# A change to a kernel

A Trainium2 kernel in Tile for eight cores. Each change is traced through the code before it is run; then its result is given, and at the end why.

## The inputs

From the reference program:

~~~python
D_MODEL = 1024
BATCH = 1
SEQ = 256
DEPTH = 1
DN_HEADS = 4
DN_HEAD_DIM = 128
DN_WIDTH = DN_HEADS * DN_HEAD_DIM
DN_CONV = 4
DN_CHUNK = 64
MB_HEADS = 8
MB_HEAD_DIM = 64
MB_WIDTH = MB_HEADS * MB_HEAD_DIM
MB_BLOCK = 256
MB_TOPK = 3
MB_QCHUNK = 32
N_BRANCH = 2
IN_COLS = 4 * DN_WIDTH + 2 * DN_HEADS + 4 * MB_WIDTH + N_BRANCH * D_MODEL
NORM_EPS = 1e-6
kernel_name = 'hybrid_deltanet_moba_gated_block'
_drawn_inputs = setup_float32
def setup_float32(seed: int = 0) -> dict:
    key = jax.random.key(0)
    ks = jax.random.split(key, 16)
    nrm = jax.random.normal
    d = D_MODEL
    dt = jnp.exp(jax.random.uniform(ks[9], (DEPTH, DN_HEADS), minval=np.log(1e-3), maxval=np.log(1e-1)))
    return {
        'x': nrm(ks[0], (BATCH, SEQ, d), jnp.float32),
        'c': nrm(ks[1], (BATCH, d), jnp.float32),
        'w_ada': nrm(ks[2], (DEPTH, d, 3 * d), jnp.float32) * (0.5 * d ** -0.5),
        'b_ada': nrm(ks[3], (DEPTH, 3 * d), jnp.float32) * 0.1,
        'g_pre': 1.0 + 0.02 * nrm(ks[4], (DEPTH, d), jnp.float32),
        'g_post': 1.0 + 0.02 * nrm(ks[5], (DEPTH, d), jnp.float32),
        'w_in': nrm(ks[6], (DEPTH, d, IN_COLS), jnp.float32) * d ** -0.5,
        'conv_w': nrm(ks[7], (DEPTH, DN_CONV, 3 * DN_WIDTH), jnp.float32) * DN_CONV ** -0.5,
        'a_log': jnp.log(jax.random.uniform(ks[8], (DEPTH, DN_HEADS), minval=1.0, maxval=16.0)),
        'dt_bias': dt + jnp.log(-jnp.expm1(-dt)),
        'dn_norm_g': 1.0 + 0.02 * nrm(ks[10], (DEPTH, DN_HEAD_DIM), jnp.float32),
        'w_proj_dn': nrm(ks[11], (DEPTH, DN_WIDTH, d), jnp.float32) * DN_WIDTH ** -0.5,
        'w_proj_mb': nrm(ks[12], (DEPTH, MB_WIDTH, d), jnp.float32) * MB_WIDTH ** -0.5,
        'w_out': nrm(ks[13], (DEPTH, d, d), jnp.float32) * d ** -0.5,
    }
def setup_float32(seed=0):
    import zlib
    import numpy as np
    out = dict(_drawn_inputs(seed))
    spreads = {}
    factors = {'g_pre': 5.577, 'g_post': 60.422, 'dn_norm_g': 27.069}
    for name, (base, spread) in spreads.items():
        noise = np.random.default_rng([zlib.crc32(name.encode()), seed]).standard_normal(out[name].shape)
        drawn = base * np.exp(spread * noise) if base else spread * noise
        out[name] = jnp.asarray(drawn.astype(out[name].dtype))
    for name, factor in factors.items():
        out[name] = (out[name] * factor).astype(out[name].dtype)
    return out
def setup_inputs():
    return {k: jnp.asarray(v).astype(jnp.bfloat16) for k, v in setup_float32(0).items()}
~~~

## The kernel

This version passes the check below. Lines that stand in the diff are not repeated here, as marked.

~~~python
import math
import numpy as np
import ml_dtypes
from concourse import mybir
import concourse.bass as bass
ALL8 = ("core_a", "core_b", "hbm")
AF = mybir.ActivationFunctionType
OP = mybir.AluOpType
AX = mybir.AxisListType
ET = mybir.EngineType
BF = mybir.dt.bfloat16
F16 = mybir.dt.float16
F32 = mybir.dt.float32
EPS = 1e-6
NEG = -1e30
def input_shard_spec():
    return {"w_ada": (None, ALL8, None), "c": (None, ALL8)}
def _const_pack():
    p = np.arange(128)
    P, F = p[:, None], p[None, :]
    ident = np.eye(128)
    mi = np.where(P > F, NEG, 0.0)
    m16s = ((P // 16) == (F // 16)) & (F > P)
    moff = (P // 16) < (F // 16)
    blk = (P % 32) == (F % 32)
    sel = np.zeros((128, 2, 128))
    for b in range(2):
        for j in range(4):
            sel[2 * j + b, b, 32 * j:32 * j + 32] = 1.0
    return np.concatenate([ident, mi, m16s, moff, blk, sel.reshape(128, 256)], axis=1).astype(ml_dtypes.bfloat16)
def _core_pack():
    t = np.zeros((8, 8, 2), np.float32)
    for c in range(8):
# ... lines 34 to 40 stand in the diff
def kernel(tc, ins, outs):
    nc = tc.nc
    cpk = nc.inline_tensor(_const_pack(), name="cpk")
    cpc = nc.inline_tensor(_core_pack(), name="cpc")
    with tc.sbuf_pool(name="sb", bufs=1) as sb, tc.psum_pool(name="ps", bufs=8) as pp, \
            tc.manual_schedule(engines={ET.PE, ET.Activation, ET.DVE, ET.SP}):
        _body(tc, nc, ins, outs, cpk, cpc, sb, pp)
def _body(tc, nc, ins, outs, cpk, cpc, sb, pp):
# ... lines 49 to 55 stand in the diff
        return sb.tile(shape, dt, name=name)
    def mm(o, l, r, start=True, stop=True, **kw):
        PE.matmul(o, lhsT=l, rhs=r, start=start, stop=stop, **kw)
    def ts(o, i, s1, s2=None, op0=OP.mult, op1=None, eng=None):
        kw = {} if op1 is None else {"op1": op1}
        (eng or V).tensor_scalar(out=o, in0=i, scalar1=s1, scalar2=s2, op0=op0, **kw)
    def tt(o, a, b, op, eng=None):
        (eng or V).tensor_tensor(out=o, in0=a, in1=b, op=op)
    stt = V.scalar_tensor_tensor
    act = A.activation
    def bcast(dst, src, stream, rearrange=None, repeat=None, **kx):
        with tc.collective(replica_groups=G, shared_outs=[dst], sems=1, stream=stream) as cc:
            kw = {"rearrange": rearrange} if rearrange else {"repeat": repeat}
            inc = cc.remote_dma_broadcast_einops(dst, src, remote_sem=cc.sems[0], **kw, **kx)
# ... lines 70 to 128 stand in the diff
    c1h = float(np.float32(np.asarray(c1, ml_dtypes.bfloat16)))
    epsr = T([128, 2, 128], BF, "epsr")
    V.memset(epsr[:, 0, :], c1h)
    V.memset(epsr[:, 1, :], c1 - c1h)
    epst = T([128, 1], F32, "epst")
    V.memset(epst[:], EPS)
    epso = T([128, 1], F32, "epso")
# ... lines 136 to 184 stand in the diff
                k = 2 * k2 + kk
                mm(px[:, kk, 128 * t:128 * t + 128], xt[:, t, 128 * k:128 * k + 128], dgr[:, t, :])
        if k2 % 2 == 0:
# ... lines 188 to 224 stand in the diff
    for k in (1, 4, 7):
# ... lines 226 to 319 stand in the diff
    V.reciprocal(sj[:], den[:])
    Y = T([128, 2, 128], F16, "Y")
    NT = T([128, 2, 128], F16, "NT")
# ... lines 323 to 346 stand in the diff
        for t in range(2):
            mm(p[:, t, :], l[:, t, :], r[:, t, :], start=start, stop=stop)
    pX = ps([128, 2, 128], F16)
    for t in range(2):
        PE.transpose(pX[:, t, :], Y[:, t, :], ident16[:])
    X = pair("X")
    A.copy(X[:], pX[:])
# ... lines 354 to 443 stand in the diff
    Ft4 = pair("Ft4")
# ... lines 445 to 450 stand in the diff
    ZK3 = T([128, 2, 128], BF, "ZK3")
    tt(ZK3[:], ZK2[:], pZ[:], OP.add)
    rs = T([128, 2], F32, "rs")
# ... lines 454 to 509 stand in the diff
    tt(msz[:], ms2[:], mzs[:], OP.mult)
    pOm = ps([64, 256])
    mm(pOm[:], vn[:, 0, :], PT[:, 0:256], stop=False)
# ... lines 513 to 518 stand in the diff
    for b in (1, 0):
        pmg = ps([128, 256])
        for k in range(8):
            mm(pmg[:], wmg[:, k, b, :], hT[:, k, :], start=(k == 0), stop=(k == 7))
        ge, gl, gg = T([128, 256], F32, f"ge{b}"), T([128, 256], F32, f"gl{b}"), T([128, 256], F32, f"gg{b}")
        act(ge[:], pmg[:], AF.Exp, scale=-1.0)
        act(gl[:], ge[:], AF.Ln, bias=1.0)
# ... lines 526 to 569 stand in the diff
    bcast(mxr[:], mmx[:], "mx", rearrange="R p S r -> S p R r")
    pWo = ps([128, 256])
    for k in range(8):
        for j2 in range(4):
            mm(pWo[32 * j2:32 * j2 + 32, :], mxr[:, k, :], wo[:, k, 256 * j2:256 * j2 + 256],
               start=(k == 0), stop=(k == 7), tile_position=(0, 32 * j2))
    fsq = T([128, 256], BF, "fsq")
    fss = T([128, 1], F32, "fss")
    act(fsq[:], pWo[:], AF.Square, accum_out=fss[:])
    pfs = ps([128, 1])
    mm(pfs[:], blkf[:], fss[:])
    fln = T([128, 1], F32, "fln")
    act(fln[:], pfs[:], AF.Ln, bias=epst[:], scale=1.0 / 1024)
    fr = T([128, 1], F32, "fr")
    act(fr[:], fln[:], AF.Exp, scale=-0.5)
    gf = T([128, 256], F32, "gf")
    tt(gf[:], pWo[:], GP[:], OP.mult)
    fo = T([128, 256], BF, "fo")
    stt(fo[:], gf[:], fr[:], xo[:], OP.mult, OP.add)
    fin = T([32, 8, 4, 256], BF, "fin")
    bcast(fin[:], fo[:], "fo", repeat="R (j r) f -> S r R j f", sizes={"j": 4})
    SP.dma_start(out=out[0].rearrange("(s r) f -> r s f", s=8), in_=fin[:].rearrange("r s j f -> r s (j f)"))
~~~

## The check

Each version is built for the chip and then run in the instruction-level simulator with its race detector on. The run must end, and the outputs must be finite and agree with the reference within bounds. A version can fail by a data race, a semaphore race, a deadlock, NaN or inf, wrong values, a read of memory that it has not written, or a refusal by the build. The simulator fills memory that was never written with NaN and refuses most reads of bytes that still belong to an earlier tile. Tile gives a tile its slot at its first write; tiles of one tag take their slots in the order in which the code first writes them, while other ready work may be reordered; a deadlock over slots is found when the kernel is built.

## Change 1, to the kernel above

~~~diff
--- before.py
+++ after.py
@@ -34,7 +34,7 @@
         for tap in range(4):
             for b in range(2):
                 row = b * 4 + tap
-                ident_blk = (c % 2 == 1) and b == 1
+                ident_blk = (c % 2 == 1) and b == 0
                 t[c, row, 0] = 0.0 if ident_blk else 1.0
                 t[c, row, 1] = (1.0 if tap == 3 else 0.0) if ident_blk else 0.0
     return t
@@ -49,7 +49,6 @@
     G = [list(range(8))]
     out = outs[0]
     V, A, PE, PL, SP = nc.vector, nc.scalar, nc.tensor, nc.gpsimd, nc.sync
-    A.preload_act_table_set("natural_log_exp_and_others")
     def ps(shape, dt=F32):
         return pp.tile(shape, dt, name="ps", tag="ps")
     def T(shape, dt, name):
@@ -70,59 +69,60 @@
             cc.wait_inc(cc.sems[0], inc, acquire=[dst])
             return cc
     win = ins["w_in"][0]
+    wz = T([128, 512], BF, "wz")
+    V.memset(wz[:], 0.0)
     xt = T([128, 2, 1024], BF, "xt")
     SP.dma_start(out=xt[:, 0, :], in_=ins["x"][0, 0:128, :])
     A.dma_start(out=xt[:, 1, :], in_=ins["x"][0, 128:256, :])
+    cb = T([128, 7 * 128], BF, "cb")
+    SP.dma_start(out=cb[:, 0:256], in_=cpk[:, 0:256])
     cc_ = T([128, 1], BF, "cc_")
-    SP.dma_start(out=cc_[:], in_=ins["c"][0].rearrange("(p o) -> p o", o=1))
-    psp = SP.partition_id()
-    pte = PE.partition_id()
-    pve = V.partition_id()
-    wabs = T([128, 8], BF, "wabs")
-    A.dma_start(out=wabs[:], in_=ins["w_in"][0][bass.ds(A.partition_id() * 128, 128), 2048:2056])
-    cb = T([128, 7 * 128], BF, "cb")
-    SP.dma_start(out=cb[:], in_=cpk[:, :])
+    A.dma_start(out=cc_[:], in_=ins["c"][0].rearrange("(p o) -> p o", o=1))
     wada = T([128, 3072], BF, "wada")
     for h in range(2):
         SP.dma_start(out=wada[:, 1024 * h:1024 * h + 1024], in_=ins["w_ada"][0, :, 1024 * h:1024 * h + 1024])
+    psp = SP.partition_id()
+    wabs = T([128, 8], BF, "wabs")
+    A.dma_start(out=wabs[:], in_=win[bass.ds(A.partition_id() * 128, 128), 2048:2056])
+    A.preload_act_table_set("natural_log_exp_and_others")
+    wdn = T([128, 8, 2, 128], BF, "wdn")
+    hsp = (psp // 2) * 128
+    off1 = (psp % 2) * 512 + hsp + 512
+    off = ((psp % 2) * 1536 + hsp, off1)
     vr = T([128, 128], BF, "vr")
-    SP.dma_start(out=vr[0:24, :], in_=ins["b_ada"][0].rearrange("(k p) -> k p", p=128))
-    SP.dma_start(out=vr[24:32, :], in_=ins["g_pre"][0].rearrange("(k p) -> k p", p=128))
-    wdn = T([128, 8, 2, 128], BF, "wdn")
-    dnoff = (psp % 2) * 1024 + (psp // 2) * 128
+    cvr = T([8, 128], BF, "cvr")
+    cpt = T([8, 2], F32, "cpt")
     for h in range(2):
         for b in (1, 0):
             SP.dma_start(out=wdn[:, 4 * h:4 * h + 4, b, :],
-                         in_=win[512 * h:512 * h + 512, bass.ds(dnoff + 512 * b, 128)].rearrange("(k p) c -> p k c", p=128))
-        if h == 0:
-            cvr = T([8, 128], BF, "cvr")
-            SP.dma_start(out=cvr[0:4, :], in_=ins["conv_w"][0][:, bass.ds(dnoff, 128)])
-            SP.dma_start(out=cvr[4:8, :], in_=ins["conv_w"][0][:, bass.ds((psp // 2) * 128 + 512, 128)])
-            cpt = T([8, 2], F32, "cpt")
-            SP.dma_start(out=cpt[:], in_=cpc[bass.ds(psp, 1), :, :].rearrange("o r c -> (o r) c"))
-            ald = T([128, 2, 4], BF, "ald")
-            SP.dma_start(out=ald[:, 0, :], in_=ins["a_log"][0:1, :].to_broadcast([128, 4]))
-            SP.dma_start(out=ald[:, 1, :], in_=ins["dt_bias"][0:1, :].to_broadcast([128, 4]))
+                         in_=win[512 * h:512 * h + 512, bass.ds(off[b], 128)].rearrange("(k p) c -> p k c", p=128))
+            if h == 0 and b == 1:
+                SP.dma_start(out=cvr[0:4, :], in_=ins["conv_w"][0][:, bass.ds(hsp, 128)])
+                SP.dma_start(out=cvr[4:8, :], in_=ins["conv_w"][0][:, bass.ds(off1, 128)])
+                SP.dma_start(out=cpt[:], in_=cpc[bass.ds(psp, 1), :, :].rearrange("o r c -> (o r) c"))
+            if h == 0 and b == 0:
+                SP.dma_start(out=vr[0:24, :], in_=ins["b_ada"][0].rearrange("(k p) -> k p", p=128))
+                SP.dma_start(out=vr[24:32, :], in_=ins["g_pre"][0].rearrange("(k p) -> k p", p=128))
+    ald = T([128, 2, 4], BF, "ald")
+    SP.dma_start(out=ald[:, 0, :], in_=ins["a_log"][0:1, :].to_broadcast([128, 4]))
+    SP.dma_start(out=ald[:, 1, :], in_=ins["dt_bias"][0:1, :].to_broadcast([128, 4]))
     wmb = T([128, 8, 256], BF, "wmb")
     SP.dma_start(out=wmb[:], in_=win[:, bass.ds(psp * 256 + 2056, 256)].rearrange("(k p) c -> p k c", p=128))
+    SP.dma_start(out=cb[:, 256:896], in_=cpk[:, 256:896])
     SP.dma_start(out=vr[32:40, :], in_=ins["g_post"][0].rearrange("(k p) -> k p", p=128))
     SP.dma_start(out=vr[64:65, :], in_=ins["dn_norm_g"][0:1, :])
     SP.dma_start(out=wada[:, 2048:3072], in_=ins["w_ada"][0, :, 2048:3072])
     wmg = T([128, 8, 2, 128], BF, "wmg")
-    for b in range(2):
+    for b in (1, 0):
         SP.dma_start(out=wmg[:, :, b, :],
                      in_=win[:, bass.ds(psp * 128 + 4104 + 1024 * b, 128)].rearrange("(k p) c -> p k c", p=128))
+    wpm = T([64, 8, 128], BF, "wpm")
+    wpd = T([128, 4, 128], BF, "wpd")
     xo = T([128, 256], BF, "xo")
-    for j in range(4):
-        SP.dma_start(out=xo[32 * j:32 * j + 32, :], in_=ins["x"][0, bass.ds(psp * 32, 32), 256 * j:256 * j + 256])
     ident, mi, m16s_b, moff_b, blk_b = (cb[:, 128 * i:128 * i + 128] for i in range(5))
     selb = cb[0:8, 640:896]
     onesb = T([128, 128], BF, "onesb")
     V.memset(onesb[:], 1.0)
-    wz = T([128, 512], BF, "wz")
-    V.memset(wz[:], 0.0)
-    onesf = T([128, 128], F32, "onesf")
-    V.memset(onesf[:], 1.0)
     meanb = T([128, 128], BF, "meanb")
     V.memset(meanb[:], 1.0 / 128)
     c1 = 128.0 * EPS
@@ -136,49 +136,49 @@
     V.memset(epso[:], EPS + 128.0 * EPS * EPS)
     xp = T([128, 2, 259], BF, "xp")
     V.memset(xp[:, :, 0:3], 0.0)
+    pte = PE.partition_id()
+    pve = V.partition_id()
+    hv = pve // 2
     pdum = ps([128, 512])
-    for _ in range(7):
-        mm(pdum[:], wz[:, 0:128], wz[:])
-    ec = T([128, 1], F32, "ec")
-    act(ec[:], cc_[:], AF.Exp, scale=-1.0)
+    def dummy(n, w=512):
+        for _ in range(n):
+            mm(pdum[:, 0:w], wz[:, 0:128], wz[:, 0:w])
+    dummy(9)
     xsq = T([128, 2, 1024], BF, "xsq")
     xss = T([128, 2], F32, "xss")
     act(xsq[:, 0, :], xt[:, 0, :], AF.Square, accum_out=xss[:, 0:1])
+    stt(xsq[:, 1, :], xt[:, 1, :], 1.0, xt[:, 1, :], OP.mult, OP.mult, accum_out=xss[:, 1:2])
+    ec = T([128, 1], F32, "ec")
+    act(ec[:], cc_[:], AF.Exp, scale=-1.0)
+    xln = T([128, 2], F32, "xln")
+    act(xln[:], xss[:], AF.Ln, bias=epst[:], scale=1.0 / 1024)
+    xr_ = T([128, 2], F32, "xr_")
+    act(xr_[:], xln[:], AF.Exp, scale=-0.5)
     rc = T([128, 1], F32, "rc")
     ts(rc[:], ec[:], 1.0, op0=OP.add)
     rc2 = T([128, 1], F32, "rc2")
     V.reciprocal(rc2[:], rc[:])
     cs = T([128, 1], BF, "cs")
     tt(cs[:], rc2[:], cc_[:], OP.mult)
-    stt(xsq[:, 1, :], xt[:, 1, :], 1.0, xt[:, 1, :], OP.mult, OP.mult, accum_out=xss[:, 1:2])
-    xln = T([128, 2], F32, "xln")
-    act(xln[:], xss[:], AF.Ln, bias=epst[:], scale=1.0 / 1024)
-    xr_ = T([128, 2], F32, "xr_")
-    act(xr_[:], xln[:], AF.Exp, scale=-0.5)
-    identf = T([128, 128], F32, "identf")
-    PL.tensor_copy(identf[:], ident)
+    dgr = T([128, 2, 128], BF, "dgr")
+    for t in range(2):
+        ts(dgr[:, t, :], ident, xr_[:, t:t + 1])
     ident16 = T([128, 128], F16, "ident16")
     PL.tensor_copy(ident16[:], ident)
-    m16s = T([128, 128], F16, "m16s")
-    PL.tensor_copy(m16s[:], m16s_b)
-    moff = T([128, 128], F16, "moff")
-    PL.tensor_copy(moff[:], moff_b)
     trif = T([128, 128], F32, "trif")
-    ts(trif[:], mi, -1.0, op0=OP.is_gt)
-    dgr = T([128, 2, 128], BF, "dgr")
-    for t in range(2):
-        ts(dgr[:, t, :], ident, xr_[:, t:t + 1])
+    ts(trif[:], mi, -1.0, op0=OP.is_gt, eng=PL)
+    ntri = T([128, 128], F32, "ntri")
+    ts(ntri[:], mi, -1.0, -1.0, OP.is_gt, OP.mult, eng=PL)
+    suf = T([128, 128], F32, "suf")
+    ts(suf[:], mi, -1.0, op0=OP.is_lt, eng=PL)
     wabx = T([128, 8, 8], BF, "wabx")
     bcast(wabx[:], wabs[:], "wab", repeat="R p f -> S p R f")
     pa = ps([128, 16])
-    for b in range(16):
-        mm(pa[:, b:b + 1], wada[:, 128 * b:128 * b + 128], cs[:])
-    mine = T([128, 16], F32, "mine")
-    V.tensor_copy(mine[:], pa[:])
-    every = T([128, 8, 16], F32, "every")
-    bcast(every[:], mine[:], "e0", repeat="R p f -> S p R f")
     xnT = T([128, 8, 256], BF, "xnT")
-    for k2 in range(4):
+    def ada(lo, hi):
+        for b in range(lo, hi):
+            mm(pa[:, b:b + 1], wada[:, 128 * b:128 * b + 128], cs[:])
+    def xtr(k2):
         px = ps([128, 2, 256])
         for kk in range(2):
             for t in range(2):
@@ -188,37 +188,31 @@
             A.copy(xnT[:, 2 * k2:2 * k2 + 2, :], px[:])
         else:
             V.tensor_copy(xnT[:, 2 * k2:2 * k2 + 2, :], px[:])
-    pvr = ps([128, 32], BF)
-    PE.transpose(pvr[:], vr[0:32, :], ident[0:32, 0:32])
-    vec = T([128, 32], F32, "vec")
-    V.tensor_copy(vec[:], pvr[:])
-    bias1 = T([128, 16], F32, "bias1")
-    V.tensor_copy(bias1[:, 0:8], vec[:, 0:8])
-    ts(bias1[:, 8:16], vec[:, 8:16], 1.0, op0=OP.add)
+    ada(0, 8)
+    xtr(0)
+    ada(8, 16)
+    mine = T([128, 16], F32, "mine")
+    V.tensor_copy(mine[:], pa[:])
+    every = T([128, 9, 16], F32, "every")
+    bcast(every[:, 0:8, :], mine[:], "e0", repeat="R p f -> S p R f")
+    for k2 in range(1, 4):
+        xtr(k2)
+    pvr = ps([128, 48], BF)
     cw = T([8, 128], BF, "cw")
     ts(cw[:], cvr[:], cpt[:, 0:1], cpt[:, 1:2], OP.mult, OP.add)
-    pcw = ps([128, 8], BF)
-    PE.transpose(pcw[:], cw[:], ident[0:8, 0:8])
-    cwT = T([128, 8], F32, "cwT")
-    V.tensor_copy(cwT[:], pcw[:])
+    PE.transpose(pvr[:, 0:32], vr[0:32, :], ident[0:32, 0:32])
+    PE.transpose(pvr[:, 32:40], cw[:], ident[0:8, 0:8])
+    vec = T([128, 40], F32, "vec")
+    V.tensor_copy(vec[:], pvr[:, 0:40])
+    V.tensor_copy(every[:, 8, 0:8], vec[:, 0:8])
+    ts(every[:, 8, 8:16], vec[:, 8:16], 1.0, op0=OP.add)
     dg = T([128, 8, 128], BF, "dg")
-    for i in (4, 5, 6, 7, 0, 1, 2, 3):
-        ts(dg[:, i, :], ident, cwT[:, i:i + 1], eng=PL)
-    hv = pve // 2
-    wown = T([128, 8, 2], BF, "wown")
-    ts(wown[:, :, 0:1], wabx[:, :, bass.ds(hv, 1)], -1.0)
-    V.tensor_copy(wown[:, :, 1:2], wabx[:, :, bass.ds(hv + 4, 1)])
-    al1 = T([128, 2], F32, "al1")
-    V.tensor_copy(al1[:, 0:1], ald[:, 0, bass.ds(hv, 1)])
-    V.tensor_copy(al1[:, 1:2], ald[:, 1, bass.ds(hv, 1)])
-    ea = T([128, 1], F32, "ea")
-    act(ea[:], al1[:, 0:1], AF.Exp)
-    nea = T([128, 1], F32, "nea")
-    ts(nea[:], ea[:], -1.0)
-    red = T([128, 16], F32, "red")
-    V.tensor_reduce(red[:], every[:].rearrange("p r f -> p f r"), axis=AX.X, op=OP.add)
+    for b in (1, 0):
+        tt(dg[:, 4 * b:4 * b + 4, :], ident.unsqueeze(1).to_broadcast([128, 4, 128]),
+           vec[:, 32 + 4 * b:36 + 4 * b].unsqueeze(2).to_broadcast([128, 4, 128]), OP.mult, eng=PL)
+    dummy(3)
     mod = T([128, 16], F32, "mod")
-    tt(mod[:], red[:], bias1[:], OP.add)
+    V.tensor_reduce(mod[:], every[:].rearrange("p r f -> p f r"), axis=AX.X, op=OP.add)
     Asc = T([128, 8], F32, "Asc")
     tt(Asc[:], mod[:, 8:16], vec[:, 24:32], OP.mult)
     hT = T([128, 8, 256], BF, "hT")
@@ -226,94 +220,106 @@
         act(hT[:, k, :], xnT[:, k, :], AF.Identity, scale=Asc[:, k:k + 1], bias=mod[:, k:k + 1])
     for k in (0, 2, 3, 5, 6):
         ts(hT[:, k, :], xnT[:, k, :], Asc[:, k:k + 1], mod[:, k:k + 1], OP.mult, OP.add)
+        if k == 0:
+            wown = T([128, 8, 2], BF, "wown")
+            ts(wown[:, :, 0:1], wabx[:, :, bass.ds(hv, 1)], -1.0)
+            V.tensor_copy(wown[:, :, 1:2], wabx[:, :, bass.ds(hv + 4, 1)])
+    al1 = T([128, 4], F32, "al1")
+    V.tensor_copy(al1[:, 0:1], ald[:, 0, bass.ds(hv, 1)])
+    for t in range(2):
+        V.tensor_copy(al1[:, 2 + t:3 + t], ald[:, 1, bass.ds(hv, 1)])
+    ea = T([128, 1], F32, "ea")
+    act(ea[:], al1[:, 0:1], AF.Exp)
+    nea = T([128, 1], F32, "nea")
+    ts(nea[:], ea[:], -1.0)
     pdn = [ps([128, 256]), ps([128, 256])]
-    pab = [ps([128, 2]), ps([128, 2])]
-    for i, k in enumerate(range(8)):
+    pab = ps([128, 2, 2])
+    mm(pab[:].rearrange("p t x -> p (t x)"), wz[:, 0:128], wz[:, 0:4], stop=False)
+    for k in range(8):
         for b in (1, 0):
-            mm(pdn[b][:], wdn[:, k, b, :], hT[:, k, :], start=(i == 0), stop=(i == 7))
+            mm(pdn[b][:], wdn[:, k, b, :], hT[:, k, :], start=(k == 0), stop=(k == 7))
         for t in range(2):
-            mm(pab[t][:], hT[:, k, 128 * t:128 * t + 128], wown[:, k, :], start=(i == 0), stop=(i == 7))
+            mm(pab[:, t, :], hT[:, k, 128 * t:128 * t + 128], wown[:, k, :], start=False, stop=(k == 7 and t == 1))
     A.copy(xp[:, 1, 3:259], pdn[1][:])
-    V.tensor_copy(xp[:, 0, 3:259], pdn[0][:])
     xa = T([128, 2], F32, "xa")
-    bl = T([128, 2], F32, "bl")
-    for t in range(2):
-        ts(xa[:, t:t + 1], pab[t][:, 1:2], al1[:, 1:2], op0=OP.add)
-    for t in range(2):
-        ts(bl[:, t:t + 1], pab[t][:, 0:1], 80.0, op0=OP.min)
+    tt(xa[:], pab[:, :, 1], al1[:, 2:4], OP.add)
     xab = T([128, 2], F32, "xab")
     stt(xab[:], xa[:], -1.0, xa[:], OP.mult, OP.max)
+    V.tensor_copy(xp[:, 0, 3:259], pdn[0][:])
     xe = T([128, 2], F32, "xe")
     act(xe[:], xab[:], AF.Exp, scale=-1.0)
     xl = T([128, 2], F32, "xl")
     act(xl[:], xe[:], AF.Ln, bias=1.0)
-    eb = T([128, 2], F32, "eb")
-    act(eb[:], bl[:], AF.Exp)
     spl = T([128, 2], F32, "spl")
     stt(spl[:], xa[:], 0.0, xl[:], OP.max, OP.add)
     gm = T([128, 2], F32, "gm")
     ts(gm[:], spl[:], nea[:, 0:1])
+    bl = T([128, 2], F32, "bl")
+    ts(bl[:], pab[:, :, 0], 80.0, op0=OP.min)
+    eb = T([128, 2], F32, "eb")
     eb1 = T([128, 2], F32, "eb1")
-    ts(eb1[:], eb[:], 1.0, op0=OP.add)
     pmb = [None, None]
+    def mbproj(b, lo, hi):
+        if lo == 0:
+            pmb[b] = ps([128, 256])
+        for k in range(lo, hi):
+            mm(pmb[b][:], wmb[:, k, 128 * b:128 * b + 128], hT[:, k, :], start=(k == 0), stop=(k == 7))
     pcv = [None, None]
-    for b in (1, 0):
+    def conv(b):
         pcv[b] = ps([128, 256])
         for tap in range(4):
             mm(pcv[b][:], dg[:, 4 * b + tap, :], xp[:, b, tap:tap + 256], start=(tap == 0), stop=(tap == 3))
+    mbproj(0, 0, 4)
+    conv(1)
+    conv(0)
+    mbproj(0, 4, 8)
     pR0 = ps([128, 128])
     pR1 = ps([128, 2, 128])
     pC = ps([128, 4])
+    mm(pC[:, 0:2], ntri[:], gm[:])
+    mm(pC[:, 2:3], suf[:], gm[:, 0:1])
     mm(pR0[:], gm[:, 0:1].to_broadcast([128, 128]), trif[:], stop=False)
     mm(pR0[:], ident, mi, start=False)
-    mm(pR1[:, 0, :], gm[:, 1:2].to_broadcast([128, 128]), trif[:])
     mm(pR1[:, 1, :], gm[:, 1:2].to_broadcast([128, 128]), trif[:], stop=False)
     mm(pR1[:, 1, :], ident, mi, start=False)
-    mm(pC[:, 0:2], trif[:], gm[:])
-    mm(pC[:, 2:3], onesf[:], gm[:, 0:1])
+    mm(pR1[:, 0, :], gm[:, 1:2].to_broadcast([128, 128]), trif[:])
     y = T([128, 2, 256], BF, "y")
     se = [T([128, 256], F32, f"se{b}") for b in range(2)]
     sl = [T([128, 256], F32, f"sl{b}") for b in range(2)]
     sg = [T([128, 256], F32, f"sg{b}") for b in range(2)]
-    for b in (1, 0):
-        act(se[b][:], pcv[b][:], AF.Exp, scale=-1.0)
-    bcol = T([128, 3], F32, "bcol")
-    ts(bcol[:, 0:2], pC[:, 0:2], -1.0)
-    tt(bcol[:, 2:3], pC[:, 2:3], bcol[:, 0:1], OP.add)
-    for b in (1, 0):
-        act(sl[b][:], se[b][:], AF.Ln, bias=1.0)
-        act(sg[b][:], sl[b][:], AF.Exp, scale=-1.0)
     E0 = T([128, 256], F16, "E0")
     E1 = T([128, 128], F16, "E1")
+    bcol = T([128, 3], F32, "bcol")
+    act(se[1][:], pcv[1][:], AF.Exp, scale=-1.0)
+    act(se[0][:], pcv[0][:], AF.Exp, scale=-1.0)
+    act(sl[1][:], se[1][:], AF.Ln, bias=1.0)
+    act(sg[1][:], sl[1][:], AF.Exp, scale=-1.0)
+    act(eb[:], bl[:], AF.Exp)
+    V.tensor_copy(bcol[:], pC[:, 0:3])
     act(E0[:, 0:128], pR0[:], AF.Exp, bias=bcol[:, 0:1])
     act(E1[:], pR1[:, 1, :], AF.Exp, bias=bcol[:, 1:2])
+    act(sl[0][:], se[0][:], AF.Ln, bias=1.0)
+    act(sg[0][:], sl[0][:], AF.Exp, scale=-1.0)
     act(E0[:, 128:256], pR1[:, 0, :], AF.Exp, bias=bcol[:, 2:3])
     sqk = T([128, 256], BF, "sqk")
     tt(y[:, 1, :], pcv[1][:], sg[1][:], OP.mult)
+    vx = T([128, 8 * 256], BF, "vx")
+    bcast(vx[:].rearrange("p (r f) -> p r f", r=8), y[:, 1, :], "vx", repeat="R p f -> S p R f")
     tt(sqk[:], y[:, 1, :], y[:, 1, :], OP.mult)
-    tt(y[:, 0, :], pcv[0][:], sg[0][:], OP.mult)
-    vz = T([128, 8 * 512], BF, "vz")
-    bcast(vz[:].rearrange("p (r f) -> p r f", r=8), y[:].rearrange("p b f -> p (b f)"), "vz",
-          repeat="R p f -> S p R f")
-    for b in range(2):
-        pmb[b] = ps([128, 256])
-        for k in range(8):
-            mm(pmb[b][:], wmb[:, k, 128 * b:128 * b + 128], hT[:, k, :], start=(k == 0), stop=(k == 7))
+    ts(eb1[:], eb[:], 1.0, op0=OP.add)
+    EY = T([128, 2, 128], F16, "EY")
+    EN = T([128, 2, 128], F16, "EN")
+    tt(EY[:, 0, :], E0[:, 0:128], m16s_b, OP.mult)
+    tt(EY[:, 1, :], E1[:], m16s_b, OP.mult)
+    tt(EN[:, 0, :], E0[:, 0:128], moff_b, OP.mult, eng=PL)
+    tt(EN[:, 1, :], E1[:], moff_b, OP.mult, eng=PL)
     pss = ps([128, 2])
-    for t in range(2):
-        mm(pss[:, t:t + 1], sqk[:, 128 * t:128 * t + 128], onesb[:, 0:1])
     pKk = ps([128, 384])
     mm(pKk[:, 0:256], y[:, 1, 0:128], y[:, 1, :])
     mm(pKk[:, 256:384], y[:, 1, 128:256], y[:, 1, 128:256])
-    pKq = ps([128, 384])
-    mm(pKq[:, 0:256], y[:, 1, 0:128], y[:, 0, :])
-    mm(pKq[:, 256:384], y[:, 1, 128:256], y[:, 0, 128:256])
-    EY = T([128, 2, 128], F16, "EY")
-    EN = T([128, 2, 128], F16, "EN")
-    tt(EY[:, 0, :], E0[:, 0:128], m16s[:], OP.mult)
-    tt(EY[:, 1, :], E1[:], m16s[:], OP.mult)
-    tt(EN[:, 0, :], E0[:, 0:128], moff[:], OP.mult, eng=PL)
-    tt(EN[:, 1, :], E1[:], moff[:], OP.mult, eng=PL)
+    for t in range(2):
+        mm(pss[:, t:t + 1], sqk[:, 128 * t:128 * t + 128], onesb[:, 0:1])
+    mbproj(1, 0, 8)
     den = T([128, 2], F32, "den")
     stt(den[:], pss[:], EPS, eb1[:], OP.add, OP.mult)
     sj = T([128, 2], F32, "sj")
@@ -323,24 +329,6 @@
     dblk = (pKk[:, 0:128], pKk[:, 256:384])
     for t in range(2):
         stt(Y[:, t, :], dblk[t], sj[:, t:t + 1], EY[:, t, :], OP.mult, OP.mult)
-    for t in range(2):
-        stt(NT[:, t, :], dblk[t], sj[:, t:t + 1], EN[:, t, :], OP.mult, OP.mult)
-    mbs = T([64, 8, 256], BF, "mbs")
-    for b in range(2):
-        A.copy(mbs[:, 2 * b, :], pmb[b][0:64, :])
-        A.copy(mbs[:, 2 * b + 1, :], pmb[b][64:128, :])
-    PL.tensor_copy(mbs[:, 4:8, :], mbs[:, 0:4, :])
-    mbx = T([64, 8 * 256], BF, "mbx")
-    ccmb = bcast(mbx[:].rearrange("p (r f) -> p r f", r=8), mbs[:], "mb", rearrange="R p S f -> S p R f")
-    wpm = T([64, 8, 128], BF, "wpm")
-    wpd = T([128, 4, 128], BF, "wpd")
-    SP.dma_start(out=wpm[:], in_=ins["w_proj_mb"][0][:, bass.ds(psp * 128, 128)].rearrange("(k p) c -> p k c", p=64))
-    SP.dma_start(out=wpd[:], in_=ins["w_proj_dn"][0][:, bass.ds(psp * 128, 128)].rearrange("(k p) c -> p k c", p=128))
-    wo = T([128, 8, 1024], BF, "wo")
-    for h in range(8):
-        ld = SP.dma_start(out=wo[:, h, :], in_=ins["w_out"][0, 128 * h:128 * h + 128, :])
-        if h == 0:
-            tc.add_manual_dep(ld.ins, ccmb.last_trigger.ins.name, mybir.DependencyInfo(mybir.DependencyClass.Sync, mybir.DependencyReason.DATA))
     def pair(name):
         return T([128, 2, 128], F16, name)
     def mm2(p, l, r, start=True, stop=True):
@@ -354,90 +342,127 @@
     Gt = pair("Gt0")
     for t in range(2):
         tt(Gt[:, t, :], ident16[:], Y[:, t, :], OP.subtract)
-    pN = ps([128, 2, 128], F16)
-    for t in range(2):
-        PE.transpose(pN[:, t, :], NT[:, t, :], ident16[:])
+    tt(y[:, 0, :], pcv[0][:], sg[0][:], OP.mult)
+    zx = T([128, 8 * 256], BF, "zx")
+    mbs = T([64, 8, 256], BF, "mbs")
+    A.copy(mbs[:, 0, :], pmb[0][0:64, :])
+    pa1, pa2 = ps([128, 2, 128]), ps([128, 2, 128])
+    mm2(pa1, Y, X)
+    mm2(pa2, X, Y)
+    pKq = ps([128, 384])
+    mm(pKq[:, 0:256], y[:, 1, 0:128], y[:, 0, :])
+    mm(pKq[:, 256:384], y[:, 1, 128:256], y[:, 0, 128:256])
+    X2, Y2 = pair("X2"), pair("Y2")
+    A.copy(X2[:], pa1[:])
+    V.tensor_copy(Y2[:], pa2[:])
+    A.copy(mbs[:, 1, :], pmb[0][64:128, :])
+    for t in range(2):
+        stt(NT[:, t, :], dblk[t], sj[:, t:t + 1], EN[:, t, :], OP.mult, OP.mult)
     N = pair("N")
     A21 = T([128, 128], F16, "A21")
     Q0 = T([128, 256], F16, "Q0")
     Q1 = T([128, 128], F16, "Q1")
-    pa1, pa2 = ps([128, 2, 128]), ps([128, 2, 128])
-    mm2(pa1, Y, X)
-    mm2(pa2, X, Y)
-    X2, Y2 = pair("X2"), pair("Y2")
-    A.copy(X2[:], pa1[:])
-    V.tensor_copy(Y2[:], pa2[:])
-    A.copy(N[:], pN[:])
-    stt(A21[:], pKk[:, 128:256], sj[:, 0:1], E0[:, 128:256], OP.mult, OP.mult)
     pG = ps([128, 2, 128])
     mm2(pG, X2, Gt)
     pa1, pa2 = ps([128, 2, 128]), ps([128, 2, 128])
     mm2(pa1, Y2, X2)
     mm2(pa2, X2, Y2)
     X4, Y4, Gt1 = pair("X4"), pair("Y4"), pair("Gt1")
+    tt(Gt1[:], pG[:], Gt[:], OP.add)
     A.copy(X4[:], pa1[:])
-    tt(Gt1[:], pG[:], Gt[:], OP.add)
     A.copy(Y4[:], pa2[:])
-    stt(Q0[:], pKq[:, 0:256], sj[:, 0:1], E0[:], OP.mult, OP.mult)
+    A.copy(mbs[:, 2, :], pmb[1][0:64, :])
+    V.tensor_copy(mbs[:, 3, :], pmb[1][64:128, :])
+    PL.tensor_copy(mbs[:, 4:8, :], mbs[:, 0:4, :])
+    mbx = T([64, 8 * 256], BF, "mbx")
+    ccmb = bcast(mbx[:].rearrange("p (r f) -> p r f", r=8), mbs[:], "mb", rearrange="R p S f -> S p R f")
+    bcast(zx[:].rearrange("p (r f) -> p r f", r=8), y[:, 0, :], "zx", repeat="R p f -> S p R f")
+    SP.dma_start(out=wpm[:], in_=ins["w_proj_mb"][0][:, bass.ds(psp * 128, 128)].rearrange("(k p) c -> p k c", p=64))
+    SP.dma_start(out=wpd[:], in_=ins["w_proj_dn"][0][:, bass.ds(psp * 128, 128)].rearrange("(k p) c -> p k c", p=128))
+    for j in range(4):
+        SP.dma_start(out=xo[32 * j:32 * j + 32, :], in_=ins["x"][0, bass.ds(psp * 32, 32), 256 * j:256 * j + 256])
+    wo = T([128, 8, 1024], BF, "wo")
+    for h in range(8):
+        ld = SP.dma_start(out=wo[:, h, :], in_=ins["w_out"][0, 128 * h:128 * h + 128, :])
+        if h == 0:
+            tc.add_manual_dep(ld.ins, ccmb.last_trigger.ins.name,
+                              mybir.DependencyInfo(mybir.DependencyClass.Sync, mybir.DependencyReason.DATA))
+    pN = ps([128, 2, 128], F16)
+    for t in range(2):
+        PE.transpose(pN[:, t, :], NT[:, t, :], ident16[:])
+    A.copy(N[:], pN[:])
     pG = ps([128, 2, 128])
     mm2(pG, X4, Gt1)
     pa1 = ps([128, 2, 128])
     mm2(pa1, Y4, X4)
     X8, Gt2 = pair("X8"), pair("Gt2")
+    tt(Gt2[:], pG[:], Gt1[:], OP.add)
     A.copy(X8[:], pa1[:])
-    tt(Gt2[:], pG[:], Gt1[:], OP.add)
-    stt(Q1[:], pKq[:, 256:384], sj[:, 1:2], E1[:], OP.mult, OP.mult)
+    stt(A21[:], pKk[:, 128:256], sj[:, 0:1], E0[:, 128:256], OP.mult, OP.mult)
     lnk = T([128, 2], F32, "lnk")
     act(lnk[:], pss[:], AF.Ln, bias=epst[:])
     vsc = T([128, 2], F32, "vsc")
     act(vsc[:], lnk[:], AF.Exp, scale=0.5)
-    ot = ((pte // 2) * 2 + 1) * 512
-    otv = ((pve // 2) * 2 + 1) * 512
-    pV = ps([128, 2, 128])
-    for t in range(2):
-        mm(pV[:, t, :], vz[:, bass.ds(ot + 128 * t, 128)], ident)
-    Vb = T([128, 2, 128], BF, "Vb")
-    for t in range(2):
-        act(Vb[:, t, :], pV[:, t, :], AF.Copy, scale=vsc[:, t:t + 1])
+    pag = ps([128, 8])
+    for b in range(8):
+        mm(pag[:, b:b + 1], wada[:, 2048 + 128 * b:2048 + 128 * b + 128], cs[:])
     pG = ps([128, 2, 128])
     mm2(pG, X8, Gt2)
     Gt3 = pair("Gt3")
     tt(Gt3[:], pG[:], Gt2[:], OP.add)
+    mine2 = T([128, 8], F32, "mine2")
+    V.tensor_copy(mine2[:], pag[:])
+    every2 = T([128, 8, 8], F32, "every2")
+    bcast(every2[:], mine2[:], "e1", repeat="R p f -> S p R f")
+    ot = ((pte // 2) * 2 + 1) * 256
+    otv = ((pve // 2) * 2 + 1) * 256
+    pV = ps([128, 2, 128])
+    for t in range(2):
+        mm(pV[:, t, :], vx[:, bass.ds(ot + 128 * t, 128)], ident)
+    Vb = T([128, 2, 128], BF, "Vb")
+    for t in range(2):
+        act(Vb[:, t, :], pV[:, t, :], AF.Copy, scale=vsc[:, t:t + 1])
+    stt(Q1[:], pKq[:, 256:384], sj[:, 1:2], E1[:], OP.mult, OP.mult)
     mo = (pte // 4) * 256
     mov = (pve // 4) * 256
+    pF, pFt, pZ = ps([128, 2, 128]), ps([128, 2, 128]), ps([128, 2, 128])
+    mm2(pFt, N, Gt3)
+    mm2(pF, Gt3, N)
+    mm(pZ[:, 1, :], Gt3[:, 1, :], ident16[:])
+    mm(pZ[:, 0, :], Gt3[:, 0, :], Vb[:, 0, :])
+    F1, Ft1 = pair("F1"), pair("Ft1")
+    ZK = T([128, 2, 128], BF, "ZK0")
+    V.tensor_copy(Ft1[:], pFt[:])
+    A.copy(F1[:], pF[:])
+    A.copy(ZK[:], pZ[:])
+    stt(Q0[:], pKq[:, 0:256], sj[:, 0:1], E0[:], OP.mult, OP.mult)
     pS0 = ps([128, 128])
     mm(pS0[:], mbx[:, bass.ds(mo, 128)], mbx[:, bass.ds(mo + 512, 128)], stop=False)
     mm(pS0[:], mi, ident, start=False)
     pS1 = ps([128, 256])
     mm(pS1[:], mbx[:, bass.ds(mo + 128, 128)], mbx[:, bass.ds(mo + 512, 256)], stop=False)
     mm(pS1[:, 128:256], mi, ident, start=False)
-    pF, pFt, pZ = ps([128, 2, 128]), ps([128, 2, 128]), ps([128, 2, 128])
-    mm2(pFt, N, Gt3)
-    mm2(pF, Gt3, N)
-    mm(pZ[:, 0, :], Gt3[:, 0, :], Vb[:, 0, :])
-    mm(pZ[:, 1, :], Gt3[:, 1, :], ident16[:])
-    F1, Ft1 = pair("F1"), pair("Ft1")
-    ZK = T([128, 2, 128], BF, "ZK0")
-    V.tensor_copy(Ft1[:], pFt[:])
-    A.copy(F1[:], pF[:])
-    A.copy(ZK[:], pZ[:])
-    mx = T([128, 2], F32, "mx")
-    V.tensor_reduce(mx[:, 0:1], pS0[:], axis=AX.X, op=OP.max)
-    V.tensor_reduce(mx[:, 1:2], pS1[:], axis=AX.X, op=OP.max)
-    nmx = T([128, 2], F32, "nmx")
-    ts(nmx[:], mx[:], -0.125)
     pZ, pF, pFt = ps([128, 2, 128]), ps([128, 2, 128]), ps([128, 2, 128])
     mm2(pFt, F1, Ft1)
     mm2(pF, Ft1, F1)
     mm2(pZ, Ft1, ZK)
     F2, Ft2 = pair("F2"), pair("Ft2")
     ZK1 = T([128, 2, 128], BF, "ZK1")
+    V.tensor_copy(Ft2[:], pFt[:])
     A.copy(F2[:], pF[:])
-    V.tensor_copy(Ft2[:], pFt[:])
     tt(ZK1[:], ZK[:], pZ[:], OP.subtract)
-    P = T([128, 3, 128], BF, "P")
-    sm = T([128, 2], F32, "sm")
-    act(P[:, 0, :], pS0[:], AF.Exp, bias=nmx[:, 0:1], scale=0.125, accum_out=sm[:, 0:1])
+    mx = T([128, 2], F32, "mx")
+    V.tensor_reduce(mx[:, 0:1], pS0[:], axis=AX.X, op=OP.max)
+    V.tensor_reduce(mx[:, 1:2], pS1[:], axis=AX.X, op=OP.max)
+    nmx = T([128, 2], F32, "nmx")
+    ts(nmx[:], mx[:], -0.125)
+    pvn = ps([128, 2, 64])
+    for t in range(2):
+        mm(pvn[:, t, :], mbx[:, bass.ds(mo + 4 * 256 + 128 * t, 128)], ident[0:64, 0:64])
+    vn = T([128, 2, 64], BF, "vn")
+    A.copy(vn[:], pvn[:])
+    mzs = T([64, 256], BF, "mzs")
+    PL.tensor_copy(mzs[:], mbx[:, bass.ds((PL.partition_id() // 4) * 256 + 6 * 256, 256)])
     pZ, pFt = ps([128, 2, 128]), ps([128, 2, 128])
     mm2(pFt, F2, Ft2)
     mm2(pZ, Ft2, ZK1)
@@ -445,6 +470,9 @@
     ZK2 = T([128, 2, 128], BF, "ZK2")
     A.copy(Ft4[:], pFt[:])
     tt(ZK2[:], ZK1[:], pZ[:], OP.add)
+    P = T([128, 3, 128], BF, "P")
+    sm = T([128, 2], F32, "sm")
+    act(P[:, 0, :], pS0[:], AF.Exp, bias=nmx[:, 0:1], scale=0.125, accum_out=sm[:, 0:1])
     act(P[:, 1:3, :].rearrange("p a f -> p (a f)"), pS1[:], AF.Exp, bias=nmx[:, 1:2], scale=0.125, accum_out=sm[:, 1:2])
     pZ = ps([128, 2, 128])
     mm2(pZ, Ft4, ZK2)
@@ -454,56 +482,53 @@
     V.reciprocal(rs[:], sm[:])
     ts(P[:, 0, :], P[:, 0, :], rs[:, 0:1])
     ts(P[:, 1:3, :], P[:, 1:3, :], rs[:, 1:2])
+    me, ml, ms2 = T([64, 256], F32, "me"), T([64, 256], F32, "ml"), T([64, 256], F32, "ms2")
+    act(me[:], mzs[:], AF.Exp, scale=-1.0)
     pR2, pP = ps([128, 128]), ps([128, 128])
     mm(pR2[:], A21[:], ZK3[:, 0, :])
     mm(pP[:], ZK3[:, 1, :], Q1[:])
-    R2 = T([128, 128], BF, "R2")
-    P22 = T([128, 128], BF, "P22")
-    A.copy(P22[:], pP[:])
-    tt(R2[:], Vb[:, 1, :], pR2[:], OP.subtract)
-    pO = ps([128, 256])
-    mm(pO[:, 0:128], ZK3[:, 0, :], Q0[:, 0:128])
-    mm(pO[:, 128:256], ZK3[:, 0, :], Q0[:, 128:256], stop=False)
-    mm(pO[:, 128:256], R2[:], P22[:], start=False)
+    pO = [ps([128, 128]), ps([128, 128])]
+    mm(pO[0][:], ZK3[:, 0, :], Q0[:, 0:128])
+    mm(pO[1][:], ZK3[:, 0, :], Q0[:, 128:256], stop=False)
     sqq = T([128, 256], BF, "sqq")
     tt(sqq[:], y[:, 0, :], y[:, 0, :], OP.mult, eng=PL)
     pM = ps([128, 256])
     mm(pM[:], epsr[:, 0, :], sqq[:], stop=False)
     mm(pM[:], epsr[:, 1, :], sqq[:], start=False, stop=False)
-    osq = T([128, 256], BF, "osq")
-    act(osq[:], pO[:], AF.Square)
-    mm(pM[:], meanb[:], osq[:], start=False)
-    pgv = ps([128, 1], BF)
-    PE.transpose(pgv[:], vr[64:65, :], ident[64:65, 64:65])
-    dng = T([128, 1], F32, "dng")
-    V.tensor_copy(dng[:], pgv[:])
-    poz = T([128, 256], F32, "poz")
-    zz = T([128, 256], F32, "zz")
-    ts(zz[:], vz[:, bass.ds(otv + 256, 256)], dng[:, 0:1])
-    tt(poz[:], pO[:], zz[:], OP.mult)
-    oln = T([128, 256], F32, "oln")
-    act(oln[:], pM[:], AF.Ln, bias=epso[:])
-    orr = T([128, 256], F32, "orr")
-    act(orr[:], oln[:], AF.Exp, scale=-0.5)
-    od = T([128, 256], BF, "od")
-    tt(od[:], poz[:], orr[:], OP.mult)
-    odx = T([128, 8, 256], BF, "odx")
-    bcast(odx[:], od[:], "od", repeat="R p f -> S p R f")
     pPT = ps([128, 3, 128], BF)
     for i in range(3):
         PE.transpose(pPT[:, i, :], P[:, i, :], ident)
+    pgv = ps([128, 16], BF)
+    PE.transpose(pgv[:, 0:1], vr[64:65, :], ident[64:65, 64:65])
+    PE.transpose(pgv[:, 8:16], vr[32:40, :], ident[32:40, 32:40])
+    R2 = T([128, 128], BF, "R2")
+    P22 = T([128, 128], BF, "P22")
+    A.copy(P22[:], pP[:])
+    tt(R2[:], Vb[:, 1, :], pR2[:], OP.subtract)
+    gv = T([128, 16], F32, "gv")
+    V.tensor_copy(gv[:, 0:1], pgv[:, 0:1])
+    V.tensor_copy(gv[:, 8:16], pgv[:, 8:16])
+    zz = T([128, 256], F32, "zz")
+    ts(zz[:], zx[:, bass.ds(otv, 256)], gv[:, 0:1])
+    mm(pO[1][:], R2[:], P22[:], start=False)
+    osq = T([128, 256], BF, "osq")
+    poz = T([128, 256], F32, "poz")
+    oln = T([128, 256], F32, "oln")
+    orr = T([128, 256], F32, "orr")
+    od = [T([128, 128], BF, f"od{t}") for t in range(2)]
+    odx = [T([128, 8, 128], BF, f"odx{t}") for t in range(2)]
+    sl_ = (slice(0, 128), slice(128, 256))
+    for t in range(2):
+        act(osq[:, sl_[t]], pO[t][:], AF.Square)
+        tt(poz[:, sl_[t]], pO[t][:], zz[:, sl_[t]], OP.mult)
+    for t in range(2):
+        mm(pM[:, sl_[t]], meanb[:], osq[:, sl_[t]], start=False, stop=(t == 1))
+    act(oln[:], pM[:], AF.Ln, bias=epso[:])
+    act(orr[:], oln[:], AF.Exp, scale=-0.5)
+    for t in range(2):
+        tt(od[t][:], poz[:, sl_[t]], orr[:, sl_[t]], OP.mult)
     PT = T([128, 384], BF, "PT")
     V.tensor_copy(PT[:], pPT[:].rearrange("p a b -> p (a b)"))
-    pvn = ps([128, 2, 64])
-    for t in range(2):
-        mm(pvn[:, t, :], mbx[:, bass.ds(mo + 4 * 256 + 128 * t, 128)], ident[0:64, 0:64])
-    vn = T([128, 2, 64], BF, "vn")
-    A.copy(vn[:], pvn[:])
-    mzv = mbx[:, bass.ds(mov + 6 * 256, 256)]
-    mzs = T([64, 256], BF, "mzs")
-    V.tensor_copy(mzs[:], mzv)
-    me, ml, ms2 = T([64, 256], F32, "me"), T([64, 256], F32, "ml"), T([64, 256], F32, "ms2")
-    act(me[:], mzs[:], AF.Exp, scale=-1.0)
     act(ml[:], me[:], AF.Ln, bias=1.0)
     act(ms2[:], ml[:], AF.Exp, scale=-1.0)
     msz = T([64, 256], F32, "msz")
@@ -513,6 +538,8 @@
     mm(pOm[:, 128:256], vn[:, 1, :], PT[:, 256:384], start=False)
     om = T([64, 256], BF, "om")
     tt(om[:], pOm[:], msz[:], OP.mult)
+    for t in range(2):
+        bcast(odx[t][:], od[t][:], f"od{t}", repeat="R p f -> S p R f")
     omx = T([64, 8, 256], BF, "omx")
     bcast(omx[:], om[:], "om", repeat="R p f -> S p R f")
     gt = []
@@ -526,44 +553,38 @@
         act(gg[:], gl[:], AF.Exp, scale=-1.0)
         gt.append(gg)
     gmb, gdn = gt
-    pa = ps([128, 8])
-    for b in range(8):
-        mm(pa[:, b:b + 1], wada[:, 2048 + 128 * b:2048 + 128 * b + 128], cs[:])
-    mine2 = T([128, 8], F32, "mine2")
-    V.tensor_copy(mine2[:], pa[:])
-    every2 = T([128, 8, 8], F32, "every2")
-    bcast(every2[:], mine2[:], "e1", repeat="R p f -> S p R f")
     red2 = T([128, 8], F32, "red2")
     V.tensor_reduce(red2[:], every2[:].rearrange("p r f -> p f r"), axis=AX.X, op=OP.add)
     gtf = T([128, 8], F32, "gtf")
     tt(gtf[:], red2[:], vec[:, 16:24], OP.add)
-    pgp = ps([128, 8], BF)
-    PE.transpose(pgp[:], vr[32:40, :], ident[32:40, 32:40])
     gpc = T([128, 8], F32, "gpc")
-    tt(gpc[:], pgp[:], gtf[:], OP.mult)
+    tt(gpc[:], gv[:, 8:16], gtf[:], OP.mult)
+    identf = T([128, 128], F32, "identf")
+    PL.tensor_copy(identf[:], ident)
+    selff = T([8, 256], F32, "selff")
+    PL.tensor_copy(selff[:], selb)
+    blkf = T([128, 128], F32, "blkf")
+    PL.tensor_copy(blkf[:], blk_b)
     pgt = ps([8, 128])
     PE.transpose(pgt[:], gpc[:], identf[:])
     gpT = T([8, 128], F32, "gpT")
     V.tensor_copy(gpT[:], pgt[:])
-    selff = T([8, 256], F32, "selff")
-    PL.tensor_copy(selff[:], selb)
-    blkf = T([128, 128], F32, "blkf")
-    PL.tensor_copy(blkf[:], blk_b)
     pGP = ps([128, 2, 128])
     for b in range(2):
         mm(pGP[:, b, :], selff[:, 128 * b:128 * b + 128], gpT[:])
     GP = T([128, 256], F32, "GP")
     A.copy(GP[:], pGP[:].rearrange("p b f -> p (b f)"))
+    pYd = [ps([128, 128]), ps([128, 128])]
+    t2 = T([128, 256], F32, "t2")
+    for t in range(2):
+        for h in range(4):
+            mm(pYd[t][:], wpd[:, h, :], odx[t][:, 2 * h, :], start=(h == 0), stop=(h == 3))
+        tt(t2[:, sl_[t]], pYd[t][:], gdn[:, sl_[t]], OP.mult)
     pYm = ps([128, 256])
     for k in range(8):
         mm(pYm[:], wpm[:, k, :], omx[:, k, :], start=(k == 0), stop=(k == 7))
     t1 = T([128, 256], F32, "t1")
     tt(t1[:], pYm[:], gmb[:], OP.mult)
-    pYd = ps([128, 256])
-    for h in range(4):
-        mm(pYd[:], wpd[:, h, :], odx[:, 2 * h, :], start=(h == 0), stop=(h == 3))
-    t2 = T([128, 256], F32, "t2")
-    tt(t2[:], pYd[:], gdn[:], OP.mult)
     mmx = T([128, 8, 32], BF, "mmx")
     tt(mmx[:].rearrange("p s r -> p (s r)"), t1[:], t2[:], OP.add)
     mxr = T([128, 8, 32], BF, "mxr")
~~~

### Trace

1. The diff, hunk by hunk.
- `_core_pack`: the identity block on odd cores moves from b=1 to b=0.
- Loads: `cb` is split at column 256. `off`, `off1` and `hsp` replace `dnoff`. `xo`, `wpm`, `wpd` and `wo` move; `onesf` goes.
- Front: `pdum` is reused by `dummy(3)`. `ntri` and `suf` are new on Pool. `every` becomes [128,9,16].
- `pvr` takes two transposes, `vec` grows to 40 columns, and `dg` is made by two Pool `tt`.
- `pab` becomes one bank, opened by a zero matmul. `pC` is fed by `ntri` and `suf`.
- `vz` splits into `vx` and `zx`, with new streams "vx" and "zx".
- The solve is reordered; `pag` and its "e1" broadcast are earlier; `mzs` moves to Pool.
- `pO`, `od`, `odx` and `pYd` are halved. `pgv` takes two transposes. "od" becomes "od0" and "od1".

2. Column offsets. On an even core, `off[0]` = hsp (q) and `off[1]` = hsp+512 (k). On core 7, hsp = 384, `off1` = 512+384+512 = 1408 (v) and `off[0]` = 1536+384 = 1920, ending at 2048 (z). The old odd layout was b=0 v, b=1 z, so the two swap. `ident_blk` now names b=0, row = tap, so z gets weight 1 at tap 3. `cvr[4:8]` loads `conv_w` at `off1`, which is k or v. These agree.

3. Consumers of the swap. `vx` broadcasts `y[:, 1, :]`, and `ot = ((pte // 2) * 2 + 1) * 256` picks the odd core of the pair, which holds v. `zx` carries `y[:, 0, :]`, read at `otv`, which is silu(z). Even cores still use y[1]=k and y[0]=q. Odd cores run the solve on v, which has been through a convolution of the same kind as k, and their `odx` entries are skipped by `odx[t][:, 2 * h, :]`. No wrong source is found.

4. Are all pieces of `cb` and `vr` written before use? `ident` and `mi` lie in `cb[:, 0:256]`; `m16s_b`, `moff_b`, `blk_b` and `selb` lie in 256:896, loaded second. `vr` rows 0:32, 32:40 and 64:65 are each loaded. `cvr` and `cpt` precede `cw`. `wada[:, 2048:3072]` precedes `pag`. All reads have a writer under the same name.

5. Bias folding. `every[:, 8, 0:8]` gets shift bias and `every[:, 8, 8:16]` gets `vec[:, 8:16]` + 1. The broadcast writes rows 0:8 only, so the regions are disjoint. The reduction over nine rows equals the old `red + bias1`. `vec[:, 32:40]` replaces `cwT`, and the Pool product for b uses columns 32+4b to 36+4b against `ident`, giving the same eight diagonals. Pool reads only SBUF here: `vec` was copied out of `pvr` by VectorE.

6. Decay sums. `trif` is 1 where P <= F, and `ntri` is -1 there. Hence `pC[:, 0:2]` is minus the cumulative sum, which the old `bcol` made with `ts(..., -1.0)`. `suf` is 1 where P > F, so `pC[:, 2:3]` is total minus the cumulative sum, as before. `bcol` copies columns 0:3, all three written. The values match.

7. `pab`. Does a later matmul clear its neighbour? `mm(pab..., wz[:, 0:128], wz[:, 0:4], stop=False)` sets the bits of all four columns with zeros, and all 16 following matmuls have `start=False`. By the Trainium skill's PSUM page these add where the bit is set. Two pairs share the bank without a second clear, so the sum stands.

8. `pM` and `pO`. `pM` is opened over 256 columns by the first `epsr` matmul; the two `meanb` matmuls add by halves. Reading the half without its own stop has a counterpart in `pS1`, whose first half also has none, and the PSUM page gives `last_mm` no effect. `pO[1]` stays open across the `pPT` and `pgv` transposes, but it is its own bank, so their clears miss it.

9. Slots, eight of tag "ps". Early order: `pdum`, `pa`, four `px`, `pvr` = 7, with `pdum` held to `dummy(3)`; `pab` is the eighth. Then `pdn[1]`, `pdn[0]` and `pmb[0]` reuse the released ones. Middle: `pmb0`, `pcv1`, `pcv0`, `pC`, `pR0`, `pR1`, `pKk`, `pss` = 8. `pmb1` needs a ninth or a release: `pcv1` has been released by the `y[:, 1, :]` product, which `pKk` itself needs. `bl` has freed `pab` before that on VectorE.

10. Later slots. After `pX`: `pmb0`, `pmb1`, `pKk`, `pss`, `pKq`, `pG`, `pa1`, `pa2` = 8. The earlier `pa1` and `pa2` were freed by the copies that feed `pG` and its neighbours; `pcv0` was freed by the `y[:, 0, :]` product, which precedes `Y2`. `pN` follows the X4, Y4 and `Gt1` reads. Tail: `pR2`, `pP`, `pO0`, `pO1`, `pM`, `pPT`, `pgv` = 7, with ZK3's `pZ` already read. No wait circle appears.

11. Engine order. ScalarE: `xe`, `xl`, `se`, `sl[1]`, `sg[1]`, `eb`, E0. VectorE: `xab`, xp copy, `spl`, `gm`, `bl`, `bcol`, `y[1]`. `eb` waits on `bl`, which waits on `xl`, earlier on ScalarE. E0 waits on `bcol`, which waits on `pC`, which waits on `gm`. Nothing waits on a later instruction of its own queue.

12. `pgv`. `PE.transpose(pgv[:, 0:1], vr[64:65, :], ...)` starts at row 64, and `PE.transpose(pgv[:, 8:16], vr[32:40, :], ...)` at row 32. Before, these had two tiles. Do they collide? The PSUM page warns that different row tiles may not write one bank at the same time, and queue order alone does not forbid overlap. The matmul order rule says starts and ends are in program order, which keeps the bytes in order but does not remove this hazard. The one-column write pads column 1 with zero; the second starts at the even column 8, so the words are disjoint and neither accumulates. On silicon this is a real open risk; whether the check models a conflict between two instructions of one in-order engine is not shown.

13. Remaining operands. `tt(xa, pab[:, :, 1], al1[:, 2:4])` has one PSUM input. `V.tensor_copy(mbs[:, 3, :], pmb[1][64:128, :])` writes 4-byte reads to SBUF at partition 0, as ScalarE does for the other halves. `mzs` on Pool reads SBUF with a Pool register. `pYd[t]` uses columns matched by `gdn[:, sl_[t]]`. Removed names (`onesf`, `m16s`, `moff`, `dng`, `cwT`, `vz`) have no remaining reader. `bcast` keeps its form with one semaphore per call; the two additional streams give nothing to test further.

14. Weighing. Values, written bytes, slots and engine order close. The riskiest new access is the second `pgv` transpose: the in-order matmul completion and the disjoint words keep its values right, while the row-tile warning leaves a possible bank conflict, the only fault candidate found. A pass is expected, with a PSUM conflict as the chief alternative.

Verdict before the run: it passes the check (chance of passing: 60 in 100).

### Result

The version failed with a data race.

~~~text
concourse.bass_interp.WorkerRaceCondition: Worker process crashed during simulation: 1 (exit code 1), 2 (exit code 1), 3 (exit code 1), 4 (exit code 1), 6 (exit code 1), 7 (exit code 1)
Worker 1 raised bass_rust.PsumBankConflict: PSUM bank conflict (core 0): PE WRITE(ps_660) and the earlier PE WRITE(ps_660) both use PSUM bank 5, partitions 0-31, and nothing orders them: the earlier instruction is PE instruction #355 and engine PE is only synchronized with PE instructions through #335. PSUM collision: two Tensor Engine matmuls from different row tiles (stationary operands at SBUF partitions 64 and 32, tiling mode 32x128) write the same PSUM bank quadrant (partitions 0-127 and 0-127) without ordering. The PE array runs different row tiles of one tiling mode concurrently; on trn [cut]
Prior Instruction I-661 :  PE Matmult out=[dt.bfloat16@ps_660_set:[[16, 128], [1, 1]]] in=[dt.bfloat16@cb_107_set+57408:[[896, 1], [1, 1]], dt.bfloat16@vr_122_set+8192:[[128, 1], [1, 128]]] start_tensor_calc=True stop_tensor_calc=True is_transpose=True tile_size=(32, 128) tile_position=(64, 0) ldweights=False  layer=timed_kernel
Current Instruction I-662 :  PE Matmult out=[dt.bfloat16@ps_660_set+8:[[16, 128], [1, 8]]] in=[dt.bfloat16@cb_107_set+28704:[[896, 8], [1, 8]], dt.bfloat16@vr_122_set+4096:[[128, 8], [1, 128]]] start_tensor_calc=True stop_tensor_calc=True is_transpose=True tile_size=(32, 128) tile_position=(32, 0) ldweights=False  update:S[PE_88]+=8 layer=timed_kernel
Prior Instruction Traceback:
File "kernel.py", line 47, in kernel
_body(tc, nc, ins, outs, cpk, cpc, sb, pp)
File "kernel.py", line 502, in _body
PE.transpose(pgv[:, 0:1], vr[64:65, :], ident[64:65, 64:65])
~~~

## Trying a fix

Step 12 named it: I-661 (rows 64) and I-662 (rows 32) are the two `pgv` transposes, both writing `ps_660`, bank 5, unordered. The message is cut after "on trn". A repair needs one bank per row tile; `pvr` is safe, since both its transposes start at row 0.

~~~diff
--- before.py
+++ after.py
@@ -499,7 +499,7 @@
     for i in range(3):
         PE.transpose(pPT[:, i, :], P[:, i, :], ident)
-    pgv = ps([128, 16], BF)
+    pgv, pgp = ps([128, 1], BF), ps([128, 8], BF)
     PE.transpose(pgv[:, 0:1], vr[64:65, :], ident[64:65, 64:65])
-    PE.transpose(pgv[:, 8:16], vr[32:40, :], ident[32:40, 32:40])
+    PE.transpose(pgp[:], vr[32:40, :], ident[32:40, 32:40])
     R2 = T([128, 128], BF, "R2")
     P22 = T([128, 128], BF, "P22")
@@ -508,5 +508,5 @@
     gv = T([128, 16], F32, "gv")
     V.tensor_copy(gv[:, 0:1], pgv[:, 0:1])
-    V.tensor_copy(gv[:, 8:16], pgv[:, 8:16])
+    V.tensor_copy(gv[:, 8:16], pgp[:])
     zz = T([128, 256], F32, "zz")
     ts(zz[:], zx[:, bass.ds(otv, 256)], gv[:, 0:1])
~~~

Two live tiles never share a bank, so the row tiles no longer meet. The count becomes `pR2`, `pP`, `pO[0]`, `pO[1]`, `pM`, `pPT`, `pgv`, `pgp` = 8, exactly the limit; every earlier tile has its last read before these, and `pOm` can take a slot freed by `R2` or `P22`. The main risk is a fault behind this one, in the halved tail or its broadcasts, which the run may not have reached. Chance of passing: 79 in 100.

The patched version passed the check.

The run confirms that separate tiles for `pgv` and `pgp` close the bank conflict, that eight live tiles fit the tag "ps", and that no fault lay hidden behind it; the patched version was not run on a chip. The patch cures the fault. It gives up only the packing of these two transposes into one tile and takes one more slot in the tail. The merged `gv` and the earlier transposes stay. One bank per row tile is not the only repair, as the try had it: a real ordering between the two transposes would also have met the rule.

## Why change 1 failed

The deciding rule is on the Trainium skill's PSUM page: different row tiles must not write one PSUM bank at the same time, and software must order them. Different columns do not help, because the hazard is per bank and quadrant. Before the change `pgv` and `pgp` were two tiles. A chip is exposed too: that page records error 1004 or silently wrong sums for such matmul pairs. These two transposes were not run on one.

The trace in hindsight. Step 12 went wrong. It found the pair, both start rows and the PSUM page's rule, then wrote that in-order completion "does not remove this hazard" and still left it open because "whether the check models a conflict between two instructions of one in-order engine is not shown". The rule it had cited is about two TensorE writes and puts the ordering on software, and nothing printed stands between the two transposes to order them. Start partitions 64 and 32 with 1 and 8 rows, against one `pgv` tile, were enough. Step 14 then ranked a pass above the only candidate it had. Its statement that in-order completion and disjoint words keep the "values right" was also false as an argument: the page cited in step 12 records silently wrong sums when matmuls from different row tiles write one bank and quadrant unordered.

Step 8 concerns other banks and holds. Step 5's `pvr` pair, `vr[0:32, :]` and `cw[:]`, was not tested for row tiles in the trace; both start at partition 0, so it is harmless. Step 9's middle list holds eight tiles, so `pmb1` is the ninth, and the release of `pcv1` that it names is enough for it. The patched version, which puts an eighth tile beside step 10's seven in the tail, passed.

To carry over. When transposes or matmuls with fewer than 128 contraction rows are packed into one PSUM tile, compare the start partitions of their stationary operands: different row tiles of one tiling mode into one bank and quadrant need a real ordering, separate tiles, or one instruction.
